# A change to a kernel

A Trainium2 kernel in Tile for eight cores. Each change is traced through the code before it is run; then its result is given, and at the end why.

## The inputs

From the reference program:

~~~python
D_MODEL = 1024
BATCH = 1
SEQ = 512
DEPTH = 1
GRID_W = 64
D_CONV = 512
CONV_K = 31
NA_HEADS = 8
NA_HEAD_DIM = 64
D_NA = NA_HEADS * NA_HEAD_DIM
D_IN = 2 * D_CONV + 3 * D_NA
D_MIX = D_CONV + D_NA
WIN_H = 8
WIN_W = 16
QB = WIN_W
KBW = 2 * WIN_W
N_COL_BLOCKS = GRID_W // QB
N_EXPERTS = 32
TOP_K = 4
D_FF = D_MODEL
SWIGLU_LIMIT = 7.0
SWIGLU_ALPHA = 1.702
MOE_BLOCK = 128
EPS = 1e-5
kernel_name = "hybrid_conformer_conv_natten2d_moe_encoder"
_drawn_inputs = setup_float32
def setup_float32(seed: int = 0) -> dict:
    key = jax.random.key(0)
    ks = jax.random.split(key, 22)
    def nrm(k, shape, scale):
        return jax.random.normal(k, shape, jnp.float32) * scale
    return {
        "x": nrm(ks[0], (BATCH, SEQ, D_MODEL), 1.0),
        "g_mix": 1.0 + nrm(ks[1], (DEPTH, D_MODEL), 0.02),
        "w_in": nrm(ks[2], (DEPTH, D_MODEL, D_IN), D_MODEL ** -0.5),
        "b_in": nrm(ks[3], (DEPTH, D_IN), 0.01),
        "conv_w": nrm(ks[4], (DEPTH, CONV_K, D_CONV), CONV_K ** -0.5),
        "conv_b": nrm(ks[5], (DEPTH, D_CONV), 0.01),
        "ln_g": 1.0 + nrm(ks[6], (DEPTH, D_CONV), 0.02),
        "ln_b": nrm(ks[7], (DEPTH, D_CONV), 0.01),
        "rpb": nrm(ks[8], (DEPTH, NA_HEADS, 2 * WIN_H - 1, 2 * WIN_W - 1), 0.02),
        "w_out": nrm(ks[9], (DEPTH, D_MIX, D_MODEL), D_MIX ** -0.5),
        "b_out": nrm(ks[10], (DEPTH, D_MODEL), 0.01),
        "g_ffn": 1.0 + nrm(ks[11], (DEPTH, D_MODEL), 0.02),
        "w_router": nrm(ks[12], (DEPTH, D_MODEL, N_EXPERTS), D_MODEL ** -0.5),
        "b_router": nrm(ks[13], (DEPTH, N_EXPERTS), 0.01),
        "w_gate": nrm(ks[14], (DEPTH, N_EXPERTS, D_MODEL, D_FF), D_MODEL ** -0.5),
        "b_gate": nrm(ks[15], (DEPTH, N_EXPERTS, D_FF), 0.01),
        "w_up": nrm(ks[16], (DEPTH, N_EXPERTS, D_MODEL, D_FF), D_MODEL ** -0.5),
        "b_up": nrm(ks[17], (DEPTH, N_EXPERTS, D_FF), 0.01),
        "w_down": nrm(ks[18], (DEPTH, N_EXPERTS, D_FF, D_MODEL), D_FF ** -0.5),
        "b_down": nrm(ks[19], (DEPTH, N_EXPERTS, D_MODEL), 0.01),
        "g_final": 1.0 + nrm(ks[20], (D_MODEL,), 0.02),
    }
def setup_float32(seed=0):
    import zlib
    import numpy as np
    out = dict(_drawn_inputs(seed))
    spreads = {}
    factors = {'ln_b': 4.794,
     'rpb': 4.608,
     'b_gate': 8.0,
     'b_up': 8.0,
     'b_down': 8.0,
     'g_final': 8.702,
     'b_in': 2.667}
    for name, (base, spread) in spreads.items():
        noise = np.random.default_rng([zlib.crc32(name.encode()), seed]).standard_normal(out[name].shape)
        drawn = base * np.exp(spread * noise) if base else spread * noise
        out[name] = __import__('jax').numpy.asarray(drawn.astype(out[name].dtype))
    for name, factor in factors.items():
        out[name] = (out[name] * factor).astype(out[name].dtype)
    return out
def setup_inputs():
    return {k: jnp.asarray(v).astype(jnp.bfloat16) for k, v in setup_float32(0).items()}
~~~

## The kernel

This version passes the check below. Parts that the changes do not touch are left out, as marked.

~~~python
import numpy as np
import ml_dtypes
import concourse.bass as bass
from concourse import mybir
F32 = mybir.dt.float32
BF = mybir.dt.bfloat16
I32 = mybir.dt.int32
ACT = mybir.ActivationFunctionType
ALU = mybir.AluOpType
AX = mybir.AxisListType
GROUPS = [list(range(8))]
CORES = ("core_a", "core_b", "hbm")
EPS = 1e-5
START = (0, 8, 24, 32)
def input_shard_spec():
    return {
        "conv_w": (None, None, CORES),
        "conv_b": (None, CORES),
        "rpb": (None, CORES, None, None),
        "w_gate": (None, CORES, None, None),
        "b_gate": (None, CORES, None),
        "w_up": (None, CORES, None, None),
        "b_up": (None, CORES, None),
        "w_down": (None, CORES, None, None),
    }
def _consts():
# ... lines 27 to 29 left out
    iota = np.tile(np.arange(128, dtype=np.float32) - 256, (128, 1))
# ... lines 31 to 38 left out
    b16 = np.tile(np.eye(16, dtype=np.float32), (8, 1))
    mk = masks.transpose(1, 0, 2).reshape(128, 96)
    return np.concatenate([idn, anti, tri, iota, mk, b16], 1).astype(ml_dtypes.bfloat16)
def kernel(tc, ins, outs):
# ... lines 43 to 48 left out
    with (
# ... lines 50 to 52 left out
        tc.tile_pool(name="dp", bufs=1, space=bass.MemoryType.DRAM) as dp,
    ):
        pp_cm = tc.psum_pool(name="pp", bufs=8)
        pp = pp_cm.__enter__()
        def ps(shape, dt=F32):
            return pp.tile(shape, dt, name="ps", tag="ps")
        c71 = cp.tile([1, 1], F32, name="c71")
        nc.vector.memset(c71[:], 71.0)
        nhalf = cp.tile([128, 4], F32, name="nhalf")
        nc.gpsimd.memset(nhalf[:], -0.5)
        def rsqrt_col(ap):
            nc.gpsimd.tensor_tensor(out=ap, in0=ap, in1=nhalf[0:ap.shape[0], 0:ap.shape[1]], op=ALU.pow)
        x_sb = wk.tile([128, 4, 1024], BF, name="x_sb", tag="b8", bufs=3)
        cst = cp.tile([128, 624], BF, name="cst")
# ... lines 67 to 71 left out
        ones_t = cp.tile([128, 128], BF, name="ones")
        ones = ones_t[:]
        id2_t = cp.tile([128, 64], BF, name="id2")
        id2 = id2_t[:]
        sel = cp.tile([128, 4, 64], BF, name="sel")
        junk = wk.tile([128, 1024], BF, name="junk")
# ... lines 78 to 85 left out
        w_in = wk.tile([128, 8, 5, 64], BF, name="w_in", tag="b5", bufs=2)
# ... lines 87 to 90 left out
        gmg = cp.tile([128, 8], BF, name="gmg")
        nc.scalar.dma_start(out=gmg[:], in_=ins["g_mix"].rearrange("o (p k) -> p (o k)", k=8))
        vr = cp.tile([16, 128], BF, name="vr")
# ... lines 94 to 97 left out
        cwr = cp.tile([32, 128], BF, name="cwr")
        rpad = dp.tile([16, padrow], BF, name="rpad")
        rsb = cp.tile([16, padrow], BF, name="rsb")
# ... lines 101 to 106 left out
        onef = cp.tile([128, 128], F32, name="onef")
        nc.gpsimd.memset(onef[:], 1.0)
        nc.gpsimd.memset(ones, 1.0)
        onb = cp.tile([128, 128], BF, name="onb")
        nc.gpsimd.memset(onb[:], 1.0 / 512)
        U = wk.tile([128, 544], BF, name="U", tag="b1", bufs=6)
        nc.gpsimd.memset(U[:], 0.0)
        toep = cp.tile([128, 8, padrow], BF, name="toep")
# ... lines 115 to 119 left out
        rows = cp.tile([33, 1024], BF, name="rows")
        bout = rows[0:1]
        w_rt = cp.tile([128, 8, 32], BF, name="w_rt")
        b_rt = cp.tile([64, 32], BF, name="b_rt")
        bgu = cp.tile([72, 128], BF, name="bgu")
        b_dn = cp.tile([48, 1024], BF, name="b_dn")
        nc.vector.memset(b_dn[:], 0.0)
        gfin = cp.tile([64, 1024], BF, name="gfin")
# ... lines 128 to 138 left out
        SYNC = mybir.DependencyInfo(mybir.DependencyClass.Sync, mybir.DependencyReason.DATA)
        NOSYNC = mybir.DependencyInfo(mybir.DependencyClass.NoSync, mybir.DependencyReason.DATA)
        pieces, stream, deep = [], [], []
        def queue_half(nm, src_, hh, quarters=False):
            t = wp.tile([128, 8, 512], BF, name=nm, tag="w")
            if quarters:
                for c in range(2):
                    for q in range(2):
                        c0 = 512 * hh + 256 * c
                        pieces.append((t[:, 4 * q:4 * q + 4, 256 * c:256 * c + 256], src_[:, 4 * q:4 * q + 4, c0:c0 + 256]))
                return t
            for q in range(4):
                pieces.append((t[:, 2 * q:2 * q + 2, :], src_[:, 2 * q:2 * q + 2, 512 * hh:512 * hh + 512]))
            return t
        def pump(n, after=None):
            for o_, i_ in pieces[:n]:
                d = nc.sync.dma_start(out=o_, in_=i_)
                depth = 4 if len(stream) > 12 and not deep else 7
                if len(stream) >= depth:
                    tc.add_manual_dep(d.ins, stream[-depth].ins.name, SYNC, reason="bound the pieces in flight")
                if stream:
                    tc.add_manual_dep(d.ins, stream[-1].ins.name, NOSYNC, reason="pieces in order")
                if after is not None:
                    tc.add_manual_dep(d.ins, after.ins.name, SYNC, reason="leave the queues to the exchange")
# ... lines 163 to 171 left out
        for hh in range(2):
            t = wp.tile([128, 8, 512], BF, name="w_out", tag="w")
# ... lines 174 to 180 left out
        def queue_gu(e):
            wgu[e] = [[queue_half(f"w{i}", wv_[e][i], b) for i in range(2)] for b in range(2)]
        def queue_d(e):
            wdn[e] = [queue_half("wd", wv_[e][2], b) for b in range(2)]
# ... lines 185 to 190 left out
        queue_d(2)
        wdn[3] = [queue_half("wd", wv_[3][2], b, quarters=True) for b in range(2)]
        pump(24)
        warm = cp.tile([128, 256], BF, name="warm")
        nc.vector.memset(warm[:], 0.0)
        pw = ps([128, 256])
        for _ in range(45):
            nc.tensor.matmul(pw[:, 0:16], lhsT=warm[:, 0:128], rhs=warm[:, 0:16], start=True, stop=True)
        for _ in range(24):
            nc.tensor.matmul(pw[:], lhsT=warm[:, 0:128], rhs=warm[:], start=True, stop=True)
        idf = cp.tile([128, 128], F32, name="idf")
        nc.vector.tensor_copy(out=idf[:], in_=idn)
        for r in (0, 64):
            nc.vector.tensor_copy(out=id2[r:r + 64], in_=idn[r:r + 64, r:r + 64])
        gmf = cp.tile([128, 8], F32, name="gmf")
        nc.vector.tensor_copy(out=gmf[:], in_=gmg[:])
        ssq = cp.tile([128, 4], F32, name="ssq")
        rst = cp.tile([128, 4], F32, name="rst")
        junk2 = wk.tile([128, 1024], BF, name="junk2", tag="b2", bufs=8)
        xT = wk.tile([128, 8, 512], BF, name="xT", tag="b8", bufs=3)
        wh = wk.tile([128, 8, 5, 64], BF, name="wh", tag="b5", bufs=2)
        wl = wk.tile([128, 8, 128], BF, name="wl", tag="b2", bufs=8)
# ... lines 213 to 227 left out
        cwh = cp.tile([128, 32], F32, name="cwh")
# ... lines 229 to 232 left out
        dg = wk.tile([128, 16, 2, 64], BF, name="dg", tag="b4", bufs=3)
        for hh in range(2):
            t_ = nc.gpsimd.tensor_tensor(out=dg[:, 8 * hh:8 * hh + 8], in0=id2.unsqueeze(1).unsqueeze(1).broadcast_to([128, 8, 2, 64]),
                                    in1=cwh[:].rearrange("p (h j) -> p j h", h=2)[:, 8 * hh:8 * hh + 8].unsqueeze(3).broadcast_to([128, 8, 2, 64]), op=ALU.mult)
            tc.add_manual_dep(t_.ins, rs_done.ins.name, SYNC, reason="token scales first")
# ... lines 238 to 242 left out
        rsh = cp.tile([128, 2, 4], BF, name="rsh")
        rsh32 = cp.tile([128, 2, 4], F32, name="rsh32")
# ... lines 245 to 247 left out
        diag = wk.tile([128, 2, 4, 128], BF, name="diag", tag="b2", bufs=8)
# ... lines 249 to 262 left out
        rsb_ = wk.tile([128, 512], F32, name="rs_b", tag="b2", bufs=8)
        nc.scalar.copy(rsb_[:], prs[:])
        nc.tensor.transpose(pcol[:, 0:16], vr[:], cst[0:16, 0:16])
        colv = cp.tile([128, 16], F32, name="colv")
        t_ = nc.vector.tensor_copy(out=colv[:], in_=pcol[:, 0:16])
        tc.add_manual_dep(t_.ins, wl_done.ins.name, SYNC, reason="weights first")
# ... lines 269 to 275 left out
        ag = wk.tile([128, 512], F32, name="ag", tag="b2", bufs=8)
        nc.vector.tensor_tensor(out=ag[:], in0=pag[:], in1=rsb_[:], op=ALU.mult)
        th = wk.tile([64, 512], F32, name="th", tag="b2", bufs=8)
        nc.scalar.activation(out=th[:], in_=ag[64:128], func=ACT.Tanh, bias=colv[64:128, 9:10], scale=0.5)
        a_sb = wk.tile([64, 512], F32, name="a_sb", tag="b2", bufs=8)
# ... lines 281 to 283 left out
        qk = wk.tile([128, 512], F32, name="qk", tag="b2", bufs=8)
        nc.vector.tensor_tensor(out=qk[:], in0=pqk[:], in1=rsb_[:], op=ALU.mult)
        nc.vector.tensor_tensor(out=U[64:128, 15:527], in0=th[:], in1=U[0:64, 15:527], op=ALU.subtract)
        qT = wk.tile([64, 512], BF, name="qT", tag="b1", bufs=6)
        kT = wk.tile([64, 512], BF, name="kT", tag="b1", bufs=6)
        nc.scalar.activation(out=qT[:].rearrange("p (n i q) -> p n i q", n=4, q=16), in_=qk[0:64, :].rearrange("p (i n q) -> p n i q", n=4, q=16), func=ACT.Identity, bias=colv[0:64, 10:11], scale=0.125)
        nc.vector.tensor_scalar(out=kT[:], in0=qk[64:128, :], scalar1=colv[64:128, 11:12], scalar2=None, op0=ALU.add)
        v32 = wk.tile([64, 512], F32, name="v32", tag="b2", bufs=8)
        nc.vector.tensor_tensor(out=v32[:], in0=pvt[:], in1=rsb_[0:64], op=ALU.mult)
        vT = wk.tile([64, 4, 8, 32], BF, name="vT", tag="b2", bufs=8)
# ... lines 294 to 299 left out
        bias = cp.tile([128, 3, 8, 32], BF, name="bias")
# ... lines 301 to 303 left out
        yx = wk.tile([128, 4, 4, 256], BF, name="yx", tag="b8", bufs=3)
        yz = nc.gpsimd.memset(yx[:], 0.0)
        tc.add_manual_dep(yz.ins, bias_done.ins.name, SYNC, reason="not needed early")
        sz = nc.gpsimd.memset(sel[:], 0.0)
        tc.add_manual_dep(sz.ins, yz.ins.name, NOSYNC, reason="not needed early")
        for n in range(4):
            nc.gpsimd.tensor_copy(out=sel[:, n, 16 * n:16 * n + 16], in_=cst[:, 608:624])
        ms = wk.tile([128, 4, 64], BF, name="ms")
        negm = cp.tile([128, 4], F32, name="negm")
        rsum = cp.tile([128, 4], F32, name="rsum")
        rinv = cp.tile([128, 4], F32, name="rinv")
        kv = kT[:].rearrange("p (i c) -> p i c", c=64)
        p_sb = wk.tile([128, 4, 256], BF, name="p_sb", tag="b2", bufs=8)
        pT_sb = wk.tile([128, 4, 2, 128], BF, name="pT_sb", tag="b2", bufs=8)
        v_sb = wk.tile([128, 8, 64], BF, name="v_sb", tag="b1", bufs=6)
        vTf = vT[:].rearrange("p n r c -> p (n r c)")
        pcv, pcx = ps([128, 512]), ps([128, 16])
        def conv_taps(lo, hi):
            for j in range(lo, hi):
                w_ = dg[:, j].rearrange("p h c -> p (h c)")
                nc.tensor.matmul(pcv[:], lhsT=w_, rhs=U[:, j:j + 512], start=j == 0, stop=j == 15)
                nc.tensor.matmul(pcx[:], lhsT=w_, rhs=U[:, j + 512:j + 528], start=j == 0, stop=j == 15)
        def scores(n):
            psc = ps([128, 8, 32])
            nc.tensor.matmul(psc[:], lhsT=anti, rhs=bias[:, (0, 1, 1, 2)[n]], start=True, stop=False)
            nc.tensor.matmul(psc[:], lhsT=qT[:, 128 * n:128 * n + 128], rhs=kv[:, :, START[n]:START[n] + 32], start=False, stop=True)
            nc.vector.tensor_reduce(out=negm[:, n:n + 1], in_=psc[:], axis=AX.XY, op=ALU.max, negate=True)
            nc.scalar.activation(out=p_sb[:, n, :], in_=psc[:].rearrange("p a b -> p (a b)"), func=ACT.Exp, bias=negm[:, n:n + 1], accum_out=rsum[:, n:n + 1])
            nc.vector.reciprocal(out=rinv[:, n:n + 1], in_=rsum[:, n:n + 1])
        def ptrans(n):
            pt = ps([128, 2, 128], BF)
            for hh in range(2):
                nc.tensor.transpose(pt[:, hh, :], p_sb[:, n, 128 * hh:128 * hh + 128], idn)
            nc.vector.tensor_copy(out=pT_sb[:, n], in_=pt[:])
# ... lines 338 to 355 left out
        clo = wk.tile([64, 512], F32, name="clo", tag="b2", bufs=8)
        nc.scalar.copy(clo[:, 0:496], pcv[64:128, 16:512])
        nc.vector.tensor_copy(out=clo[:, 496:512], in_=pcx[64:128, :])
        cT = wk.tile([64, 512], F32, name="cT", tag="b2", bufs=8)
        ct_done = nc.vector.scalar_tensor_tensor(out=cT[:], in0=pcv[0:64, :], scalar=colv[0:64, 13:14], in1=clo[:], op0=ALU.add, op1=ALU.add)
        pbg = ps([128, 72], BF)
        nc.tensor.transpose(pbg[:], bgu[:], cst[0:72, 0:72])
        bgf = cp.tile([128, 4, 8], F32, name="bgf")
        nc.vector.tensor_copy(out=bgf[:].rearrange("p e k -> p (e k)"), in_=pbg[:, 0:32])
        buf1 = cp.tile([128, 4, 8], F32, name="buf1")
        nc.vector.tensor_scalar(out=buf1[:].rearrange("p e k -> p (e k)"), in0=pbg[:, 32:64], scalar1=1.0, scalar2=None, op0=ALU.add)
        gff = cp.tile([128, 8], F32, name="gff")
        nc.vector.tensor_copy(out=gff[:], in_=pbg[:, 64:72])
        wrg = wk.tile([128, 8, 32], F32, name="wrg", tag="b1", bufs=6)
        wrh = wk.tile([128, 2, 8, 32], BF, name="wrh", tag="b1", bufs=6)
        nc.vector.tensor_tensor(out=wrg[:], in0=w_rt[:], in1=gff[:].unsqueeze(2).broadcast_to([128, 8, 32]), op=ALU.mult)
        nc.vector.tensor_copy(out=wrh[:, 0], in_=wrg[:])
        nc.vector.tensor_tensor(out=wrh[:, 1], in0=wrg[:], in1=wrh[:, 0], op=ALU.subtract)
        cr = wk.tile([128, 4, 64], F32, name="cr", tag="b1", bufs=6)
        mr = wk.tile([16, 8, 4, 64], BF, name="mr", tag="b4", bufs=3)
        ph = [ps([64, 512]), ps([64, 512])]
        for hh in range(2):
            nc.tensor.matmul(ph[hh][:], lhsT=idn[:, bass.ds((pidt % 2) * 64, 64)],
                             rhs=x_sb[:, bass.ds(pidt // 2, 1), 512 * hh:512 * hh + 512].rearrange("p o c -> p (o c)"), start=True, stop=False)
            nc.tensor.matmul(ph[hh][:], lhsT=ones[0:1, 0:64], rhs=bout[:, 512 * hh:512 * hh + 512], start=False, stop=False)
        pw2 = ps([128, 256])
        def fillers(n, after):
            for _ in range(n):
                m = nc.tensor.matmul(pw2[:], lhsT=warm[:, 0:128], rhs=warm[:], start=True, stop=True)
                tc.add_manual_dep(m.ins, after.ins.name, NOSYNC, reason="in the pause")
        with tc.collective(replica_groups=GROUPS, shared_outs=[cr[:], mr[:]], sems=2) as cc:
            inc_b = cc.remote_dma_broadcast_einops(mr[:], ms[:], remote_sem=cc.sems[1], rearrange="R (S q) n c -> S q R n c")
            inc_a = cc.remote_dma_broadcast_einops(cr[:], cT[:], remote_sem=cc.sems[0], rearrange="R (b c) (S t) -> S (R c) b t", sizes={"c": 16})
            cc.wait_inc(cc.sems[1], inc_b, acquire=[mr[:]])
            pm = ps([64, 8, 4, 16], BF)
            for r in range(8):
                for n in range(4):
                    m = nc.tensor.transpose(pm[:, r, n, :], mr[:, r, n, :], cst[0:16, 0:16])
            pmv = pm[:].rearrange("p r n q -> p r (n q)")
            mA = wk.tile([128, 4, 64], BF, name="mA")
            fillers(5, m)
            cc.wait_inc(cc.sems[0], inc_a, acquire=[cr[:]])
            def attn_part(hh, after):
                for r in range(4):
                    m = nc.tensor.matmul(ph[hh][:], lhsT=mA[:, r, :], rhs=w_out[hh][:, 4 + r, :], start=False, stop=False)
                    if r == 0:
                        tc.add_manual_dep(m.ins, after.ins.name, NOSYNC, reason="statistics first")
            crb = wk.tile([128, 4, 64], BF, name="crb", tag="b1", bufs=6)
            t_ = nc.vector.tensor_copy(out=crb[:], in_=cr[:])
            t2_ = nc.vector.tensor_copy(out=mA[0:64], in_=pmv[:, 0::2, :])
            tc.add_manual_dep(t2_.ins, t_.ins.name, NOSYNC, reason="statistics first")
            nc.scalar.copy(mA[64:128], pmv[:, 1::2, :])
            pmu = ps([128, 64])
            for r in range(4):
                m = nc.tensor.matmul(pmu[:], lhsT=onb[:], rhs=crb[:, r, :], start=r == 0, stop=r == 3)
            attn_part(0, m)
            pump(4)
            pump(16, after=ct_done)
            dlt = wk.tile([128, 4, 64], F32, name="dlt", tag="b1", bufs=6)
            nc.vector.tensor_tensor(out=dlt[:], in0=cr[:], in1=pmu[:].unsqueeze(1).broadcast_to([128, 4, 64]), op=ALU.subtract)
            sq = cp.tile([128, 4, 64], BF, name="sq")
            nc.scalar.activation(out=sq[:], in_=dlt[:], func=ACT.Square)
            pvar = ps([64, 1])
            for r in range(4):
                m = nc.tensor.matmul(pvar[:], lhsT=sq[:, r, :], rhs=onb[:, 0:1], start=r == 0, stop=r == 3)
            attn_part(1, m)
            rv = cp.tile([64, 1], F32, name="rv")
            nc.vector.tensor_scalar(out=rv[:], in0=pvar[:], scalar1=EPS, scalar2=None, op0=ALU.add)
            rsqrt_col(rv[:])
            rdg = cp.tile([64, 64], F32, name="rdg")
            nc.vector.tensor_scalar(out=rdg[:], in0=idf[0:64, 0:64], scalar1=rv[:], scalar2=None, op0=ALU.mult)
            ry = ps([128, 64])
            m = nc.tensor.matmul(ry[:], lhsT=onef[0:64, :], rhs=rdg[:], start=True, stop=True)
            fillers(11, m)
            nc.vector.tensor_tensor(out=dlt[:], in0=dlt[:], in1=ry[:].unsqueeze(1).broadcast_to([128, 4, 64]), op=ALU.mult)
            thz = wk.tile([128, 4, 64], F32, name="thz", tag="b1", bufs=6)
            zz = wk.tile([128, 4, 64], F32, name="zz", tag="b1", bufs=6)
            mT = wk.tile([128, 2, 4, 64], BF, name="mT", tag="b1", bufs=6)
            for r0 in (0, 2):
                for r in (r0, r0 + 1):
                    nc.scalar.activation(out=thz[:, r], in_=dlt[:, r], func=ACT.Tanh, scale=colv[:, r:r + 1], bias=colv[:, 4 + r:5 + r])
                    nc.vector.tensor_scalar(out=zz[:, r], in0=dlt[:, r], scalar1=colv[:, r:r + 1], scalar2=colv[:, 4 + r:5 + r], op0=ALU.mult, op1=ALU.add)
                rr = slice(r0, r0 + 2)
                nc.vector.scalar_tensor_tensor(out=thz[:, rr], in0=thz[:, rr], scalar=1.0, in1=zz[:, rr], op0=ALU.add, op1=ALU.mult)
                nc.vector.tensor_copy(out=mT[:, 0, rr], in_=thz[:, rr])
            nc.vector.tensor_tensor(out=mT[:, 1], in0=thz[:], in1=mT[:, 0], op=ALU.subtract)
            def out_proj(hh, s_, rs):
                for r in rs:
                    nc.tensor.matmul(ph[hh][:], lhsT=mT[:, s_, r, :], rhs=w_out[hh][:, r, :], start=False, stop=s_ == 1 and r == 3)
            out_proj(0, 0, (0, 1))
            out_proj(1, 0, (0, 1))
            for hh in range(2):
                out_proj(hh, 0, (2, 3))
                out_proj(hh, 1, range(4))
        h_sb = wk.tile([64, 1024], F32, name="h_sb", tag="b4", bufs=3)
        hss = cp.tile([64, 2], F32, name="hss")
        hb = cp.tile([64, 1024], BF, name="hb")
        nc.vector.tensor_copy(out=h_sb[:, 0:512], in_=ph[0][:])
        nc.scalar.copy(h_sb[:, 512:1024], ph[1][:])
        xall = wk.tile([128, 4, 1024], BF, name="xall", tag="b8", bufs=3)
        ga = cp.tile([6, 4, 8, 16], F32, name="ga")
        gT = cp.tile([48, 64], F32, name="gT")
        with tc.collective(replica_groups=GROUPS, shared_outs=[xall[:], ga[:]], sems=2) as cc:
            px = [ps([128, 4, 64]), ps([128, 4, 64])]
            xr = wk.tile([128, 2, 8, 64], BF, name="xr", tag="b2", bufs=8)
            plg = ps([64, 32])
            pw2 = ps([128, 256])
            def logits(a_, b_, ks, start=False, stop=False):
                for k in ks:
                    nc.tensor.matmul(plg[:], lhsT=xr[:, a_, k, :], rhs=wrh[:, b_, k, :], start=start and k == ks[0], stop=stop and k == ks[-1])
            for hh in range(2):
                sl = slice(512 * hh, 512 * hh + 512)
                ks = range(4 * hh, 4 * hh + 4)
                for k in ks:
                    m = nc.tensor.transpose(px[hh][:, k - 4 * hh, :], h_sb[:, 128 * k:128 * k + 128], idf[0:64, 0:64])
                if hh == 0:
                    fillers(5, m)
                nc.vector.scalar_tensor_tensor(out=junk[0:64, sl], in0=h_sb[:, sl], scalar=1.0 / 1024, in1=h_sb[:, sl], op0=ALU.mult, op1=ALU.mult, accum_out=hss[:, hh:hh + 1])
                nc.scalar.copy(xr[:, 0, ks[0]:ks[-1] + 1], px[hh][:])
                nc.vector.tensor_tensor(out=xr[:, 1, ks[0]:ks[-1] + 1], in0=px[hh][:], in1=xr[:, 0, ks[0]:ks[-1] + 1], op=ALU.subtract)
                hb_done = nc.scalar.copy(hb[:, sl], h_sb[:, sl])
                logits(0, 0, ks, start=hh == 0)
                logits(0, 1, ks)
                logits(1, 0, ks, stop=hh == 1)
            inc_a = cc.remote_dma_broadcast_einops(xall[:], hb[:], remote_sem=cc.sems[0], repeat="R (n q) c -> S (R q) n c", sizes={"q": 16})
            pump(1, after=hb_done)
            o_, i_ = pieces[0]
            pieces[0:1] = [(o_[:, k:k + 1], i_[:, k:k + 1]) for k in range(2)]
            pump(1)
            deep.append(True)
            for hh in range(2):
                pgf = ps([64, 512])
                nc.tensor.matmul(pgf[:], lhsT=ones[32:33, 0:64], rhs=rows[32:33, 512 * hh:512 * hh + 512], start=True, stop=True)
                nc.scalar.copy(gfin[:, 512 * hh:512 * hh + 512], pgf[:])
            for _ in range(12):
                nc.tensor.matmul(pw2[:], lhsT=warm[:, 0:128], rhs=warm[:], start=True, stop=True)
            hr = cp.tile([64, 1], F32, name="hr")
            nc.vector.scalar_tensor_tensor(out=hr[:], in0=hss[:, 0:1], scalar=EPS, in1=hss[:, 1:2], op0=ALU.add, op1=ALU.add)
            rsqrt_col(hr[:])
            lg = cp.tile([64, 32], F32, name="lg")
            nc.vector.scalar_tensor_tensor(out=lg[:], in0=plg[:], scalar=hr[:], in1=b_rt[:], op0=ALU.mult, op1=ALU.add)
            t8 = cp.tile([64, 8], F32, name="t8")
            nc.vector.max(out=t8[:], in_=lg[:])
            nm = cp.tile([64, 1], F32, name="nm")
            nc.vector.tensor_scalar(out=nm[:], in0=t8[:, 0:1], scalar1=-1.0, scalar2=None, op0=ALU.mult)
            ex = cp.tile([64, 32], F32, name="ex")
            nc.scalar.activation(out=ex[:], in_=lg[:], func=ACT.Exp, bias=nm[:])
            gs = cp.tile([64, 1], F32, name="gs")
            gt = cp.tile([64, 8, 6], F32, name="gt")
            gtv = gt[:, :, 0:4]
            nc.gpsimd.tensor_copy(out=gt[:, :, 4], in_=hr[:].broadcast_to([64, 8]))
            nc.vector.scalar_tensor_tensor(out=gtv, in0=lg[:].rearrange("p (s e) -> p s e", e=4), scalar=t8[:, 3:4],
                                           in1=ex[:].rearrange("p (s e) -> p s e", e=4), op0=ALU.is_ge, op1=ALU.mult, accum_out=gs[:])
            gt_done = nc.vector.tensor_copy(out=gt[:, :, 5], in_=gs[:].broadcast_to([64, 8]))
            pgt = ps([48, 64])
            m = nc.tensor.transpose(pgt[:], gt[:].rearrange("p s e -> p (s e)"), idf[0:64, 0:64])
            fillers(4, m)
            nc.vector.tensor_copy(out=gT[:], in_=pgt[:])
            inc_b = cc.remote_dma_broadcast_einops(ga[:], gT[:], remote_sem=cc.sems[1], rearrange="R (S e) (n q) -> S e n R q", sizes={"q": 16})
            gn = cp.tile([64, 48], F32, name="gn")
            nc.vector.reciprocal(out=gs[:], in_=gs[:])
            nc.vector.tensor_scalar(out=gn[:], in0=gt[:].rearrange("p s e -> p (s e)"), scalar1=gs[:], scalar2=None, op0=ALU.mult)
            pgt2 = ps([48, 64])
            m = nc.tensor.transpose(pgt2[:], gn[:], idf[0:64, 0:64])
            fillers(3, m)
            gTb = cp.tile([48, 64], BF, name="gTb")
            nc.scalar.copy(gTb[:], pgt2[:])
            pp_cm.__exit__(None, None, None)
            p2_cm = tc.psum_pool(name="p2", bufs=1)
            p2 = p2_cm.__enter__()
            B = [p2.tile([128, 512], F32, name=f"B{i}", tag=f"B{i}") for i in range(8)]
            nc.vector.memset(B[0][:], 0.0)
            nc.vector.memset(B[1][:], 0.0)
            hbias = wk.tile([64, 1024], F32, name="hbias", tag="b4", bufs=3)
            for hh in range(2):
                sl = slice(512 * hh, 512 * hh + 512)
                nc.tensor.matmul(B[6 + hh][0:64, :], lhsT=gTb[:], rhs=b_dn[:, sl], start=True, stop=True)
                nc.scalar.copy(hbias[:, sl], B[6 + hh][0:64, :])
            for i in range(2):
                nc.tensor.matmul(B[2][:, 256 * i:256 * i + 256], lhsT=warm[:, 0:128], rhs=warm[:], start=True, stop=True)
            cc.wait_inc(cc.sems[1], inc_b, acquire=[ga[:]])
            cc.wait_inc(cc.sems[0], inc_a, acquire=[xall[:]])
        pgn = B[0][:, 0:24].rearrange("p (n e) -> p n e", e=6)
        for n in range(4):
            last = nc.tensor.transpose(pgn[:, n, :], ga[:, n].rearrange("e r q -> e (r q)"), idf[0:6, 0:6])
        for i in range(2):
            d = nc.tensor.matmul(B[3][:, 256 * i:256 * i + 256], lhsT=warm[:, 0:128], rhs=warm[:], start=True, stop=True)
            tc.add_manual_dep(d.ins, last.ins.name, NOSYNC, reason="in the pause")
        nreg = [nc.tensor.shape_register(e) for e in range(4)]
        nxreg = nc.tensor.shape_register(4)
        nc.tensor.move_shape([nxreg], [[(1, 1)]])
        mk = cp.tile([128, 4, 4], BF, name="mk")
        nc.vector.tensor_scalar(out=mk[:], in0=pgn[:, :, 0:4], scalar1=0.0, scalar2=None, op0=ALU.is_gt)
        rs16 = cp.tile([128, 4], BF, name="rs16")
        nc.vector.tensor_copy(out=rs16[:], in_=pgn[:, :, 4])
        rsf = cp.tile([128, 4], F32, name="rsf")
        nc.vector.tensor_copy(out=rsf[:], in_=rs16[:])
        pct = B[2][0:1, 0:4]
        for n in range(4):
            nc.tensor.matmul(pct, lhsT=ones[:, 0:1], rhs=mk[:, n, :], start=n == 0, stop=n == 3)
        ppos = B[1][:, 0:16].rearrange("p (n e) -> p n e", e=4)
        for n in range(4):
            for m in range(n):
                nc.tensor.matmul(ppos[:, n, :], lhsT=ones, rhs=mk[:, m, :], start=m == 0, stop=False)
            last = nc.tensor.matmul(ppos[:, n, :], lhsT=tri, rhs=mk[:, n, :], start=n == 0, stop=True)
        for i in range(6, 6 + 10):
            d = nc.tensor.matmul(B[min(i, 15) // 2][:, 256 * (i % 2):256 * (i % 2) + 256], lhsT=warm[:, 0:128], rhs=warm[:], start=True, stop=True)
            tc.add_manual_dep(d.ins, last.ins.name, SYNC, reason="after the slots")
        cnt = cp.tile([1, 4], mybir.dt.uint8, name="cnt")
        nc.vector.tensor_scalar(out=cnt[:], in0=pct, scalar1=1.0, scalar2=128.0, op0=ALU.max, op1=ALU.min)
        ovt = cp.tile([1, 1], F32, name="ovt")
        nc.vector.tensor_reduce(out=ovt[:], in_=pct, axis=AX.X, op=ALU.max)
        nov = cp.tile([1, 2], I32, name="nov")
        nc.vector.tensor_scalar(out=nov[:, 0:1], in0=ovt[:], scalar1=1.0, scalar2=127.0, op0=ALU.max, op1=ALU.add)
        nc.vector.tensor_scalar(out=nov[:, 1:2], in0=nov[:, 0:1], scalar1=7, scalar2=None, op0=ALU.arith_shift_right)
        nfill = cp.tile([1, 1], I32, name="nfill")
        nsum = cp.tile([1, 1], F32, name="nsum")
        nc.scalar.activation(out=junk[0:1, 0:4], in_=pct, func=ACT.Copy, scale=-0.25, accum_out=nsum[:])
        nc.scalar.activation(out=nsum[:], in_=nsum[:], func=ACT.Tanh, bias=c71[0:1, :])
        nc.scalar.activation(out=nfill[:], in_=nsum[:], func=ACT.Copy, bias=128.0, scale=127.0)
        pos = cp.tile([128, 4, 4], F32, name="pos")
        nc.vector.scalar_tensor_tensor(out=pos[:], in0=mk[:], scalar=-256.0, in1=ppos, op0=ALU.mult, op1=ALU.add)
        P = wk.tile([128, 4, 4, 128], BF, name="P", tag="b5", bufs=2)
        def one_hot(eng, n):
            for e in range(4):
                r_ = eng.tensor_scalar(out=P[:, n, e, :], in0=iota, scalar1=pos[:, n, e:e + 1], scalar2=rsf[:, n:n + 1], op0=ALU.is_equal, op1=ALU.mult)
            return r_
        gtok = cp.tile([128, 4, 6], F32, name="gtok")
        nc.vector.tensor_copy(out=gtok[:], in_=pgn)
        def gates_over_rs2():
            ri2 = cp.tile([128, 4], F32, name="ri2")
            nc.vector.scalar_tensor_tensor(out=ri2[:], in0=rsf[:], scalar=2.0, in1=rsf[:], op0=ALU.mult, op1=ALU.mult)
            nc.vector.tensor_tensor(out=ri2[:], in0=ri2[:], in1=gtok[:, :, 5], op=ALU.mult)
            nc.vector.reciprocal(out=ri2[:], in_=ri2[:])
            gtokb = cp.tile([128, 4, 4], BF, name="gtokb")
            nc.vector.tensor_tensor(out=gtokb[:], in0=gtok[:, :, 0:4], in1=ri2[:].unsqueeze(2).broadcast_to([128, 4, 4]), op=ALU.mult)
            return gtokb
        packed = nc.tensor.value_load(cnt[:].bitcast(I32))
        vals = [(packed >> (8 * e)) & 255 for e in range(4)]
        nc.tensor.move_shape(nreg, [[(1, v)] for v in vals])
        nblk = nc.values_load(nov[0:1, 1:2], min_val=1, max_val=4)
        def overflow_block(e, posr, gtokb):
            pe_ = cp.tile([128, 4], F32, name="pe_")
            ge_ = cp.tile([128, 4], BF, name="ge_")
            bg_ = cp.tile([128, 8], F32, name="bg_")
            bu_ = cp.tile([128, 8], F32, name="bu_")
            one = bass.ds(e, 1)
            nc.vector.tensor_copy(out=pe_[:].unsqueeze(2), in_=posr[:, :, one])
            nc.vector.tensor_copy(out=ge_[:].unsqueeze(2), in_=gtokb[:, :, one])
            nc.vector.tensor_copy(out=bg_[:].unsqueeze(1), in_=bgf[:, one, :])
            nc.vector.tensor_copy(out=bu_[:].unsqueeze(1), in_=buf1[:, one, :])
            wq_ = [ins[nm][0, one].rearrange("o (k p) f -> p (o k) f", p=128) for nm in ("w_gate", "w_up", "w_down")]
            P2 = wk.tile([128, 4, 128], BF, name="P2", tag="b1", bufs=6)
            for n in range(4):
                nc.vector.tensor_scalar(out=P2[:, n, :], in0=iota, scalar1=pe_[:, n:n + 1], scalar2=rsf[:, n:n + 1], op0=ALU.is_equal, op1=ALU.mult)
            xg2 = wk.tile([128, 8, 128], BF, name="xg2", tag="b2", bufs=8)
            with tc.For_i(0, 8, 1) as k_:
                pk = B[3][:, 0:128]
                xk = wk.tile([128, 4, 128], BF, name="xk", tag="b2", bufs=8)
                gk = cp.tile([128, 1], F32, name="gk")
                nc.vector.tensor_copy(out=xk[:], in_=xall[:, :, bass.ds(k_ * 128, 128)])
                nc.vector.tensor_copy(out=gk[:], in_=gff[:, bass.ds(k_, 1)])
                for n in range(4):
                    nc.tensor.matmul(pk, lhsT=xk[:, n, :], rhs=P2[:, n, :], start=n == 0, stop=n == 3)
                nc.vector.tensor_scalar(out=xg2[:, bass.ds(k_, 1), :], in0=pk.unsqueeze(1), scalar1=gk[:], scalar2=None, op0=ALU.mult)
            pg2 = B[4][:, 0:1]
            for n in range(4):
                nc.tensor.matmul(pg2, lhsT=P2[:, n, :], rhs=ge_[:, n:n + 1], start=n == 0, stop=n == 3)
            gs2 = cp.tile([128, 1], F32, name="gs2")
            nc.vector.tensor_copy(out=gs2[:], in_=pg2)
            PT2 = wk.tile([128, 4, 128], BF, name="PT2", tag="b1", bufs=6)
            pt = B[5][:, 0:256].bitcast(BF).rearrange("p (n s) -> p n s", n=4)
            for n in range(4):
                nc.tensor.transpose(pt[:, n, :], P2[:, n, :], idn)
            nc.vector.tensor_copy(out=PT2[:], in_=pt)
            def cols(i, c):
                w_ = wk.tile([128, 8, 128], BF, name="w2", tag="b2", bufs=8)
                nc.gpsimd.dma_start(out=w_[:], in_=wq_[i][:, :, bass.ds(c * 128, 128)])
                return w_
            hT2 = wk.tile([128, 8, 128], BF, name="hT2", tag="b2", bufs=8)
            with tc.For_i(0, 8, 1) as f_:
                p2_ = [B[3][:, 0:128], B[4][:, 0:128]]
                for i in range(2):
                    w_ = cols(i, f_)
                    for k in range(8):
                        nc.tensor.matmul(p2_[i], lhsT=w_[:, k, :], rhs=xg2[:, k, :], start=k == 0, stop=k == 7)
                g2 = wk.tile([128, 3, 128], F32, name="g2", tag="b2", bufs=8)
                bb_ = cp.tile([128, 2], F32, name="bb_")
                nc.vector.tensor_copy(out=bb_[:, 0:1], in_=bg_[:, bass.ds(f_, 1)])
                nc.vector.tensor_copy(out=bb_[:, 1:2], in_=bu_[:, bass.ds(f_, 1)])
                nc.vector.tensor_scalar(out=g2[:, 0], in0=p2_[0], scalar1=bb_[:, 0:1], scalar2=7.0, op0=ALU.add, op1=ALU.min)
                nc.scalar.activation(out=g2[:, 1], in_=g2[:, 0], func=ACT.Tanh, scale=0.851)
                nc.vector.tensor_scalar(out=g2[:, 2], in0=p2_[1], scalar1=bb_[:, 1:2], scalar2=-6.0, op0=ALU.add, op1=ALU.max)
                nc.vector.tensor_scalar(out=g2[:, 2], in0=g2[:, 2], scalar1=8.0, scalar2=None, op0=ALU.min)
                nc.vector.scalar_tensor_tensor(out=g2[:, 0], in0=g2[:, 1], scalar=1.0, in1=g2[:, 0], op0=ALU.add, op1=ALU.mult)
                nc.vector.tensor_tensor(out=hT2[:, bass.ds(f_, 1), :], in0=g2[:, 0:1], in1=g2[:, 2:3], op=ALU.mult)
            y2 = wk.tile([128, 1024], BF, name="y2", tag="b2", bufs=8)
            with tc.For_i(0, 8, 1) as c_:
                w_ = cols(2, c_)
                py = B[3][:, 0:128]
                for f in range(8):
                    nc.tensor.matmul(py, lhsT=hT2[:, f, :], rhs=w_[:, f, :], start=f == 0, stop=f == 7)
                nc.vector.tensor_scalar(out=y2[:, bass.ds(c_ * 128, 128)], in0=py, scalar1=gs2[:], scalar2=None, op0=ALU.mult)
            for n in range(4):
                for hh in range(2):
                    sl = slice(512 * hh, 512 * hh + 512)
                    py = B[4 + hh][:]
                    nc.tensor.matmul(py, lhsT=PT2[:, n, :], rhs=y2[:, sl], start=True, stop=True)
                    yq = yx[:, 2 * hh:2 * hh + 2, n, :]
                    nc.vector.tensor_tensor(out=yq, in0=py.rearrange("p (q c) -> p q c", q=2), in1=yq, op=ALU.add)
        with tc.If(nblk > 1, preferred_fallthrough_block=False):
            posr = cp.tile([128, 4, 4], F32, name="posr")
            nc.vector.scalar_tensor_tensor(out=posr[:], in0=mk[:], scalar=-2000.0, in1=pos[:], op0=ALU.mult, op1=ALU.add)
            nc.vector.tensor_scalar(out=posr[:], in0=posr[:], scalar1=2000.0, scalar2=None, op0=ALU.add)
            gtb_ = gates_over_rs2()
            nc.tensor.move_shape([nxreg], [[(1, 512)]])
            with tc.For_i(1, nblk, 1):
                nc.vector.tensor_scalar(out=posr[:], in0=posr[:], scalar1=-128.0, scalar2=None, op0=ALU.add)
                with tc.For_i(0, 4, 1) as e_:
                    overflow_block(e_, posr, gtb_)
        pump(1000, after=gt_done)
        p3 = one_hot(nc.gpsimd, 3)
        for n in range(3):
            one_hot(nc.vector, n)
        xg = wk.tile([128, 8, 512], BF, name="xg", tag="b8", bufs=3)
        def gather(k, n):
            for e in range(4):
                nc.tensor.matmul(B[k][:, 128 * e:128 * e + 128].shape_from_register(nreg[e]), lhsT=xall[:, n, 128 * k:128 * k + 128],
                                 rhs=P[:, n, e, :].shape_from_register(nreg[e]), start=n == 0 and e == 0, stop=n == 2 and e == 3)
        for k in range(8):
            gather(k, 0)
        for k in range(8):
            gather(k, 1)
        nfreg = nc.tensor.shape_register(5)
        nc.tensor.move_shape([nfreg], [[(1, nc.tensor.value_load(nfill[0:1, 0:1]))]])
        for k in range(8):
            for n in (3, 2):
                gather(k, n)
            if k % 2:
                nc.vector.tensor_scalar(out=xg[:, k, :], in0=B[k][:], scalar1=gff[:, k:k + 1], scalar2=None, op0=ALU.mult)
            else:
                nc.scalar.activation(out=xg[:, k, :], in_=B[k][:], func=ACT.Copy, scale=gff[:, k:k + 1])
        gtokb = gates_over_rs2()
        y_sb = wk.tile([128, 4, 1024], BF, name="y_sb", tag="b8", bufs=3)
        hT = [wk.tile([128, 8, 128], BF, name=f"hT{i}", tag="b2", bufs=8) for i in range(2)]
        gsl = cp.tile([128, 4], F32, name="gsl")
        PT = wk.tile([128, 4, 4, 128], BF, name="PT", tag="b5", bufs=2)
        hst = wk.tile([128, 1024], BF, name="hst", tag="b2", bufs=8)
        r_ = nc.gpsimd.tensor_tensor(out=h_sb[:], in0=h_sb[:], in1=hbias[:], op=ALU.add)
        tc.add_manual_dep(r_.ins, p3.ins.name, SYNC, reason="one-hot blocks first")
        nc.gpsimd.tensor_copy(out=hst[0:64], in_=h_sb[:])
        nc.gpsimd.tensor_tensor(out=hst[64:128], in0=h_sb[:], in1=hst[0:64], op=ALU.subtract)
        for e1 in range(4):
            pt = B[4 + e1][:, 0:256].bitcast(BF).rearrange("p (n s) -> p n s", n=4)
            for n in range(4):
# ... lines 711 to 716 left out
        def gate_up(e, b, between=None):
# ... lines 718 to 727 left out
            g1 = wk.tile([128, 4, 128], BF, name="g1", tag="b1", bufs=6)
            u1 = wk.tile([128, 4, 128], BF, name="u1", tag="b1", bufs=6)
            t1 = wk.tile([128, 4, 128], BF, name="t1", tag="b2", bufs=8)
# ... lines 731 to 737 left out
            while late:
                f_ = late.pop(0)()
                if e < 4:
                    tc.add_manual_dep(f_.ins, st.ins.name, SYNC, reason="next half first")
            def finish():
                r_ = nc.vector.tensor_scalar(out=u1[:], in0=u1[:], scalar1=-6.0, scalar2=8.0, op0=ALU.max, op1=ALU.min)
                nc.vector.tensor_tensor(out=u1[:], in0=g1[:], in1=u1[:], op=ALU.mult)
                nc.vector.scalar_tensor_tensor(out=hte[:, 4 * b:4 * b + 4, :], in0=t1[:], scalar=1.0, in1=u1[:], op0=ALU.add, op1=ALU.mult)
                return r_
            late.append(finish)
        def down(e, hh):
# ... lines 749 to 757 left out
            yT = wk.tile([128, 4, 128], BF, name="yT", tag="b1", bufs=6)
# ... lines 759 to 763 left out
        def to_slots(e, hh, yT):
            pt = (B[6 + hh][:, 0:256] if e < 2 else B[5][:, 256 * hh:256 * hh + 256]).bitcast(BF)
            for c in range(4):
                nc.tensor.transpose(pt[:, 128 * c:128 * c + 128], yT[:, c, :], idn)
            return scale_y(e, hh, pt)
        def scale_y(e, hh, src):
            sl = slice(512 * hh, 512 * hh + 512)
            if e == 2 and hh:
                for i in range(2):
                    nc.vector.tensor_scalar(out=y_sb[:, e, Q[2 + i]], in0=src[:, 256 * i:256 * i + 256], scalar1=gsl[:, e:e + 1], scalar2=None, op0=ALU.mult)
            elif hh != (e == 1):
                return nc.vector.tensor_scalar(out=y_sb[:, e, sl], in0=src, scalar1=gsl[:, e:e + 1], scalar2=None, op0=ALU.mult)
            else:
                return nc.scalar.activation(out=y_sb[:, e, sl], in_=src, func=ACT.Copy, scale=gsl[:, e:e + 1])
        def fill():
            for _ in range(2):
                nc.tensor.matmul(B[5][:, 256:512].shape_from_register(nfreg), lhsT=warm[:, 0:128], rhs=warm[:].shape_from_register(nfreg), start=True, stop=True)
        gate_up(0, 0)
        gate_up(0, 1)
# ... lines 783 to 794 left out
        def slots_1():
            to_slots(1, 0, yT[0])
            to_slots(1, 1, yT[1])
        gate_up(3, 0, slots_1)
        ysend = wp.tile([128, 4, 1024], BF, name="ysend", tag="w")
        yr = wp.tile([128, 4, 1024], BF, name="yr", tag="w")
        oall = wp.tile([128, 4, 1024], BF, name="oall", tag="w")
        hs = wp.tile([64, 1024], BF, name="hs", tag="w")
        osc = wp.tile([128, 4, 1024], BF, name="osc", tag="w")
        fall = cp.tile([128, 4, 1], F32, name="fall")
        fss = cp.tile([64, 4], F32, name="fss")
        fs = cp.tile([64, 1], F32, name="fs")
        fr = cp.tile([64, 1], F32, name="fr")
        ov = out.rearrange("o (p n) d -> (o p) n d", n=4)
        L, R_ = slice(0, 512), slice(512, 1024)
        Q = [slice(256 * q, 256 * q + 256) for q in range(4)]
        QB = (2, 6, 0, 2)
        def scatter(q, es, b0=None, last=3, first=0):
            b0 = QB[q] if b0 is None else b0
            for e in es:
                for n in range(4):
                    d = B[b0 + n // 2][:, 256 * (n % 2):256 * (n % 2) + 256]
                    m = nc.tensor.matmul(d, lhsT=PT[:, e, n, :], rhs=y_sb[:, e, Q[q]], start=e == first and n % 2 == 0 and n <= 2 * (e == 0), stop=e == last and n % 2 == 1)
                    if e == 0 and n % 2:
                        nc.tensor.matmul(B[b0 + n // 2][:].shape_from_register(nxreg), lhsT=idn,
                                         rhs=yx[:, q, n - 1:n + 1, :].rearrange("p n c -> p (n c)").shape_from_register(nxreg), start=False, stop=False)
            return m
        part = wk.tile([128, 4, 256], BF, name="part", tag="b2", bufs=8)
        def park():
            scatter(3, (0, 1), 4, 1)
            nc.scalar.copy(part[:, 0:2], B[4][:].rearrange("p (n c) -> p n c", n=2))
            nc.vector.tensor_copy(out=part[:, 2:4], in_=B[5][:].rearrange("p (n c) -> p n c", n=2))
        def unpark():
            nc.tensor.matmul(B[QB[3] + 1][:], lhsT=idn, rhs=part[:, 2:4, :].rearrange("p n c -> p (n c)"), start=True, stop=False)
        def quarter_down(q):
            py = B[4][:, 256 * (q % 2):256 * (q % 2) + 256].rearrange("p (c s) -> p c s", c=2)
            for f in range(8):
                for c in range(2):
                    c0 = 256 * (q % 2) + 128 * c
                    nc.tensor.matmul(py[:, c, :].shape_from_register(nreg[3]), lhsT=wdn[3][q // 2][:, f, c0:c0 + 128],
                                     rhs=hT[1][:, f, :].shape_from_register(nreg[3]), start=f == 0 and c == 0, stop=f == 7 and c == 1)
            yT = wk.tile([128, 2, 128], BF, name="yT", tag="b1", bufs=6)
            nc.scalar.copy(yT[:], py)
            return yT
        def quarter_slots(q, yT):
            pt = B[5][:, 128 * q:128 * q + 128].bitcast(BF)
            for c in range(2):
                nc.tensor.transpose(pt[:, 128 * c:128 * c + 128], yT[:, c, :], idn)
            nc.vector.tensor_scalar(out=y_sb[:, 3, Q[q]], in0=pt, scalar1=gsl[:, 3:4], scalar2=None, op0=ALU.mult)
        def evac(q):
            nc.vector.tensor_copy(out=ysend[:, 0:2, Q[q]], in_=B[QB[q]][:].rearrange("p (n c) -> p n c", n=2))
            nc.scalar.copy(ysend[:, 2:4, Q[q]], B[QB[q] + 1][:].rearrange("p (n c) -> p n c", n=2))
        def residual(pf, sl):
            m = nc.tensor.matmul(pf, lhsT=id2, rhs=hst[:, sl], start=True, stop=False)
            tc.add_manual_dep(m.ins, last_s.ins.name, NOSYNC, reason="the last quarter first")
        with tc.collective(replica_groups=GROUPS, shared_outs=[yr[:], oall[:], fall[:]], shared_ins=[ysend[:], hs[:], fr[:]], sems=8) as cc:
            pf = [B[i][0:64, 0:256] for i in (6, 5, 7, 4)]
            def send(k, sl):
                return cc.remote_dma_broadcast_einops(yr[:, :, sl], ysend[:, :, sl], remote_sem=cc.sems[k],
                                                      rearrange="R (S q) n c -> S (R q) n c", sizes={"q": 16})
# ... lines 855 to 862 left out
            tc.add_manual_dep(t_.ins, tanh_.ins.name, NOSYNC, reason="the table of the root after the last tanh")
# ... lines 864 to 892 left out
            def gather(q):
# ... lines 894 to 900 left out
                if q == 3:
                    tc.add_manual_dep(h_.ins, r_.ins.name, NOSYNC, reason="the token scales first")
# ... lines 903 to 906 left out
            def publish(k, dst, src):
                return cc.remote_dma_broadcast_einops(dst, src, remote_sem=cc.sems[k], repeat="R (q n) c -> S (R q) n c", sizes={"q": 16})
# ... lines 909 to 925 left out
            def scaled(eng, n, sl):
                if eng is nc.scalar:
                    eng.activation(out=osc[:, n, sl], in_=oall[:, n, sl], func=ACT.Copy, scale=fall[:, n, :])
                else:
                    eng.tensor_scalar(out=osc[:, n, sl], in0=oall[:, n, sl], scalar1=fall[:, n, :], scalar2=None, op0=ALU.mult)
# ... lines 931 to 941 left out
~~~

## The check

Each version is built for the chip and then run in the instruction-level simulator with its race detector on. The run must end, and the outputs must be finite and agree with the reference within bounds. A version can fail by a data race, a semaphore race, a deadlock, NaN or inf, wrong values, a read of memory that it has not written, or a refusal by the build. The simulator fills memory that was never written with NaN and refuses most reads of bytes that still belong to an earlier tile. Tile gives a tile its slot at its first write; tiles of one tag take their slots in the order in which the code first writes them, while other ready work may be reordered; a deadlock over slots is found when the kernel is built.

## Change 1, to the kernel above

~~~diff
--- before.py
+++ after.py
@@ -508,16 +508,14 @@
                                            in1=ex[:].rearrange("p (s e) -> p s e", e=4), op0=ALU.is_ge, op1=ALU.mult, accum_out=gs[:])
             gt_done = nc.vector.tensor_copy(out=gt[:, :, 5], in_=gs[:].broadcast_to([64, 8]))
             pgt = ps([48, 64])
-            m = nc.tensor.transpose(pgt[:], gt[:].rearrange("p s e -> p (s e)"), idf[0:64, 0:64])
-            fillers(4, m)
+            nc.tensor.transpose(pgt[:], gt[:].rearrange("p s e -> p (s e)"), idf[0:64, 0:64])
             nc.vector.tensor_copy(out=gT[:], in_=pgt[:])
             inc_b = cc.remote_dma_broadcast_einops(ga[:], gT[:], remote_sem=cc.sems[1], rearrange="R (S e) (n q) -> S e n R q", sizes={"q": 16})
             gn = cp.tile([64, 48], F32, name="gn")
             nc.vector.reciprocal(out=gs[:], in_=gs[:])
             nc.vector.tensor_scalar(out=gn[:], in0=gt[:].rearrange("p s e -> p (s e)"), scalar1=gs[:], scalar2=None, op0=ALU.mult)
             pgt2 = ps([48, 64])
-            m = nc.tensor.transpose(pgt2[:], gn[:], idf[0:64, 0:64])
-            fillers(3, m)
+            nc.tensor.transpose(pgt2[:], gn[:], idf[0:64, 0:64])
             gTb = cp.tile([48, 64], BF, name="gTb")
             nc.scalar.copy(gTb[:], pgt2[:])
             pp_cm.__exit__(None, None, None)
@@ -537,10 +535,7 @@
             cc.wait_inc(cc.sems[0], inc_a, acquire=[xall[:]])
         pgn = B[0][:, 0:24].rearrange("p (n e) -> p n e", e=6)
         for n in range(4):
-            last = nc.tensor.transpose(pgn[:, n, :], ga[:, n].rearrange("e r q -> e (r q)"), idf[0:6, 0:6])
-        for i in range(2):
-            d = nc.tensor.matmul(B[3][:, 256 * i:256 * i + 256], lhsT=warm[:, 0:128], rhs=warm[:], start=True, stop=True)
-            tc.add_manual_dep(d.ins, last.ins.name, NOSYNC, reason="in the pause")
+            nc.tensor.transpose(pgn[:, n, :], ga[:, n].rearrange("e r q -> e (r q)"), idf[0:6, 0:6])
         nreg = [nc.tensor.shape_register(e) for e in range(4)]
         nxreg = nc.tensor.shape_register(4)
         nc.tensor.move_shape([nxreg], [[(1, 1)]])
@@ -558,7 +553,7 @@
             for m in range(n):
                 nc.tensor.matmul(ppos[:, n, :], lhsT=ones, rhs=mk[:, m, :], start=m == 0, stop=False)
             last = nc.tensor.matmul(ppos[:, n, :], lhsT=tri, rhs=mk[:, n, :], start=n == 0, stop=True)
-        for i in range(6, 6 + 10):
+        for i in range(6, 6 + 8):
             d = nc.tensor.matmul(B[min(i, 15) // 2][:, 256 * (i % 2):256 * (i % 2) + 256], lhsT=warm[:, 0:128], rhs=warm[:], start=True, stop=True)
             tc.add_manual_dep(d.ins, last.ins.name, SYNC, reason="after the slots")
         cnt = cp.tile([1, 4], mybir.dt.uint8, name="cnt")
~~~

### Trace

1. The hunks, in order.
 - Hunk 1a: `m = nc.tensor.transpose(pgt...)` loses its name, and `fillers(4, m)` goes. It touches `pgt` and the `pw2` bank of tag "ps".
 - Hunk 1b: the same for `pgt2` and `fillers(3, m)`. Again `pw2`.
 - Hunk 2: the four transposes into `pgn` (bank `B[0]`) lose the name `last`. Two dummy matmuls into `B[3]`, columns 0:256 and 256:512, go together with their NOSYNC edges.
 - Hunk 3: `range(6, 6 + 10)` becomes `range(6, 6 + 8)`. This loop writes halves of banks `B[min(i, 15) // 2]`.

2. Hunks 1a and 1b. Does anything need the removed name `m`? After `fillers(4, m)` the old code rebinds `m` at `pgt2`, and after `fillers(3, m)` the next binding is `for m in range(n)`, a loop variable. No line between reads `m`. `fillers` writes only `pw2[:]`, which no printed line reads; its edges were NOSYNC. `pw2` of the second collective still has its first write at `fillers(5, m)` in the `hh == 0` pass, and the twelve later matmuls follow. The order of first writes in tag "ps" (`px`, `plg`, `pw2`, `pgf`, `pgt`, `pgt2`) is therefore unchanged, because the removed writes were never a tile's first. The users of `pgt` and `pgt2`, namely `nc.vector.tensor_copy(out=gT[:], in_=pgt[:])` and `nc.scalar.copy(gTb[:], pgt2[:])`, keep their producers.

3. Hunk 2, the name `last`. The next reader is `tc.add_manual_dep(d.ins, last.ins.name, SYNC, reason="after the slots")`. Before it, `last = nc.tensor.matmul(ppos[:, n, :], lhsT=tri, ...)` runs for n = 0..3, so the name is bound by that loop.

4. Hunk 2, bank `B[3]`. Does a read of `B[3]` depend on the two removed writes? Up to the end of the gather, the readers are `overflow_block` (`pk = B[3][:, 0:128]`), which writes its own 128 columns first, and the evacuation of `B[3]` in the gather, which reads all of it. The hunk 3 loop at i = 6 writes `B[3][:, 0:256]` and at i = 7 `B[3][:, 256:512]`, both kept. `B[3]` is still filled on all 128 partitions before the gather.

5. Hunk 3, the loop by hand. Old trips:
 - i = 6, 7: 6 // 2 = 3, 7 // 2 = 3, so `B[3]`, both halves.
 - i = 8, 9: `B[4]`. i = 10, 11: `B[5]`. i = 12, 13: `B[6]`. i = 14, 15: `B[7]`.
 New trips stop at i = 13. `B[3]` to `B[6]` keep both halves; `B[7]` gets neither. The lhsT is `warm[:, 0:128]`, 128 columns, so each old trip wrote zeros on 128 partitions. The question becomes who else writes `B[7]` before it is read.

6. Other writers of the eight banks before the gather.
 - `nc.vector.memset(B[0][:], 0.0)` and the same for `B[1]`: complete.
 - `B[2]`: `for i in range(2): nc.tensor.matmul(B[2][:, 256 * i:256 * i + 256], ...)`: complete.
 - `B[6]` and `B[7]`: `nc.tensor.matmul(B[6 + hh][0:64, :], lhsT=gTb[:], rhs=b_dn[:, sl], ...)`. `gTb` is [48, 64], so 64 output rows: partitions 0:64 only, 512 columns.
 - `overflow_block` names `B[3]`, `B[4]`, `B[5]` only, and runs only if `nblk > 1`.
 Partitions 64:128 of `B[7]` thus have no printed writer before the gather.

7. Does the gather write the rest itself? For k = 7, `gather(k, n)` writes `B[k][:, 128 * e:128 * e + 128].shape_from_register(nreg[e])`, with rhs under the same register. The register comes from `nc.tensor.move_shape(nreg, [[(1, v)] for v in vals])`, and `vals` unpacks `cnt`, the number of tokens for each of the four local experts, held to 1..128 by `scalar1=1.0, scalar2=128.0, op0=ALU.max, op1=ALU.min`. So expert e writes columns 128e to 128e + v_e − 1 in all four n trips, and columns 128e + v_e to 128e + 127 stay untouched.

 With numbers: 512 tokens pick 4 experts each, 2048 picks over 32 experts, 64 on average. For an expert with v = 64, columns 64:128 of its block are not written. All 32 counts reaching 128 would take 4096 picks, twice what exists (leaving exact ties in the logits aside), so on at least one core some columns are unwritten whatever the routing.

8. Who reads them? In the last gather loop k = 7 is odd, so `nc.vector.tensor_scalar(out=xg[:, k, :], in0=B[k][:], scalar1=gff[:, k:k + 1], ...)` reads `B[7][:]` whole, 128 partitions × 512 columns. That includes partitions 64:128 × columns 128e + v_e and up, which nothing wrote as tile `B7`.

 Could `start=n == 0 and e == 0` supply data there? The Trainium skill's PSUM page says that such a first matmul clears the written-bits of the whole 2 KiB bank on its quadrants but not the data; bytes it does not write keep what they held. So the flag puts no value there.

9. What do those bytes hold? `pp` has eight slots of one bank and is closed by `pp_cm.__exit__`; the eight `B` tiles of `p2` then take the same eight banks, PSUM having only eight per partition. The bytes belong to an earlier "ps" tile, or were never written on those partitions. `B7` got its slot at the hbias matmul, which covers partitions 0:64 alone. To read either is to read memory that tile `B7` has not written.

10. The same test on the neighbours: `B[6]`, also half written by hbias, is completed by i = 12, 13, which stay. `B[4]` and `B[5]` are completed by i = 8..11. Only `B[7]` is exposed. The removed trips carried a SYNC edge only onto themselves, so no other instruction loses a wait.

11. Weighing. Removing the fillers of hunks 1 and 2 is harmless. Trips i = 14, 15 in hunk 3 were the only full write of `B[7]` ahead of the register-shaped gather. No dependency is missing, so neither a race nor a deadlock precedes it, and shapes and space are unchanged. The forecast is a refusal at the evacuation for k = 7, on every schedule, as a read of bytes that tile `B7` never wrote.

Verdict before the run: it reads memory that it has not written, or goes out of bounds (chance of passing: 3 in 100).

### Result

The version read memory that it had not written, or went out of bounds.

~~~text
concourse.bass_interp.WorkerFailure: Worker process crashed during simulation: 1 (exit code 1), 2 (exit code 1), 3 (exit code 1), 4 (exit code 1), 5 (exit code 1), 6 (exit code 1), 7 (exit code 1), 8 (exit code 1)
Worker 1 raised RuntimeError: Attempt to read data for psum tensor B7_864 (id: 46) accessed memory that's potentially conflicting with
- ps_307 (line 58, id: 3)
- ps_522 (line 58, id: 18)
~~~

## Trying a fix

Steps 5 to 9 found this fault. B7_864 (id 46) is `B[7]`; ps_307 (id 3) and ps_522 (id 18) are earlier tiles from line 58, `return pp.tile(...)`. `range(6, 6 + 8)` must again reach i = 14 and 15, the only complete write.

~~~diff
--- before.py
+++ after.py
@@ -554,5 +554,5 @@
                 nc.tensor.matmul(ppos[:, n, :], lhsT=ones, rhs=mk[:, m, :], start=m == 0, stop=False)
             last = nc.tensor.matmul(ppos[:, n, :], lhsT=tri, rhs=mk[:, n, :], start=n == 0, stop=True)
-        for i in range(6, 6 + 8):
+        for i in range(6, 6 + 10):
             d = nc.tensor.matmul(B[min(i, 15) // 2][:, 256 * (i % 2):256 * (i % 2) + 256], lhsT=warm[:, 0:128], rhs=warm[:], start=True, stop=True)
             tc.add_manual_dep(d.ins, last.ins.name, SYNC, reason="after the slots")
~~~

Trips 14 and 15 again write both halves of `B[7]` on 128 partitions before the register-shaped gather, while the other removed matmuls stay out. `B[3]` is now first written at i = 6 and 7, which cover all 512 columns, and each bank has its own tag, so no slot order shifts. No space is added. The small remaining risk is a second fault hidden behind the crash, such as an ordering that the removed fillers happened to give. Chance of passing: 96 in 100.

The patched version passed the check.

The patched version passed the check; it was not run on a chip. The patch cures the fault: `B[7]` gets zeros on all 128 partitions before the gather. It gives up the third hunk, two of the eleven dummy matmuls that the change removed; the other nine stay out. Those hunks passed together, and no run tested one alone. The ordering fault that the forecast allowed for did not show.

## Why change 1 failed

The deciding rule comes from the check's description: most reads of bytes that still belong to an earlier tile are refused. A whole-bank read after register-shaped writes therefore needs other writes, as the same tile, of every byte that the register-shaped writes may leave out. Here hbias covers partitions 0:64 of `B[7]`. Before the change, trips i = 14 and 15 covered the rest, with zeros in both halves on all 128 partitions.

On a chip, a stale column of `xg` would feed only slots past the count. Whether that reaches the output depends on the left-out parts of `gate_up` and `down`, so harm there is unclear (not run).

The trace in hindsight. Steps 5 to 8 decided it, and they hold: the bank arithmetic of the loop, the half write by hbias, the counts from `cnt` and the full read at k = 7. One detail is false and harmless: step 2 lists `plg` before `pw2` in the order of first writes. In the `hh == 0` pass `fillers(5, m)` writes `pw2` before `logits` writes `plg`, and `px[1]` is first written after both. The edit leaves that order unchanged all the same.

The failing run settles the alternative that step 9 left open: the simulator refused bytes of earlier "ps" tiles. The passing run fits the claims of steps 2, 4 and 11 that the removals of hunks 1 and 2 are harmless: the patched version leaves all nine of those matmuls out, and the trips at i = 6 and 7 alone fill `B[3]`.

To carry over. When dummy or warm-up matmuls are trimmed, check whether any of them is the only write, as its own tile, of bytes that a later instruction reads. Count partitions as well as columns: the writes that stay must together cover the read, and a register-shaped write covers only what its count gives.
